# A change to a kernel

A Trainium2 kernel in raw Bass. Each change is traced through the code before it is run; then its result is given, and at the end why.

## The inputs

From the reference program:

~~~python
D_MODEL = 1024
BATCH = 1
SEQ = 256
DEPTH = 2
GRID_W = 64
CTX_LEN = 256
N_HEADS = 8
N_KV_HEADS = 2
HEAD_DIM = 128
Q_PER_KV = N_HEADS // N_KV_HEADS
ROPE_THETA = 10000.0
Q_BLOCK = 128
GLA_HEADS = 4
GLA_DK = D_MODEL // 2 // GLA_HEADS
GLA_DV = D_MODEL // GLA_HEADS
GLA_RANK = 16
GLA_TAU = 16.0
GLA_CHUNK = 64
CONV_CH = D_MODEL
CONV_WIDTH = 31
D_FF = -(-8 * D_MODEL // (3 * 256)) * 256
ALPHA = (2.0 * DEPTH) ** 0.25
BETA = (8.0 * DEPTH) ** -0.25
NORM_EPS = 1e-6
ATT_Q = N_HEADS * HEAD_DIM
ATT_KV = N_KV_HEADS * HEAD_DIM
GLA_K = GLA_HEADS * GLA_DK
GLA_V = GLA_HEADS * GLA_DV
N_BRANCH = 3
MEM_SPLITS = (ATT_KV, ATT_KV, GLA_K, GLA_V, 2 * GLA_RANK)
REST_SPLITS = (ATT_Q, GLA_K, GLA_V, 2 * CONV_CH, N_BRANCH * D_MODEL)
MEM_COLS = sum(MEM_SPLITS)
IN_COLS = MEM_COLS + sum(REST_SPLITS)
D_MIX = D_MODEL
N_MIXERS = 4
D_GROUP = D_MIX // N_MIXERS
MLA_HEADS = 4
MLA_Q_RANK = D_MODEL // 4
MLA_KV_RANK = D_MODEL // 8
MLA_NOPE = 64
MLA_ROPE = 32
CONV_WIDTH_2 = 3
def setup_inputs(seed=0):
    out = dict(first_inputs(seed))
    for name, value in second_inputs(seed + 1).items():
        if name != "x":
            out[name + "_2"] = value
    return out
def setup_inputs(seed=0):
    import zlib
    import numpy as np
    out = dict(_drawn_inputs(seed))
    spreads = {}
    factors = {'ctx': 4.276,
     'c_ctx': 3.286,
     'b_ada': 3.908,
     'q_norm': 38.585,
     'k_norm': 40.969,
     'gla_w_a2': 8.0,
     'gla_b_a': 5.518,
     'gla_norm': 58.639,
     'conv_b_dw': 8.0,
     'conv_ln_g': 35.425,
     'conv_ln_b': 30.262,
     'mla_q_norm_2': 3.652}
    for name, (base, spread) in spreads.items():
        noise = np.random.default_rng([zlib.crc32(name.encode()), seed]).standard_normal(out[name].shape)
        drawn = base * np.exp(spread * noise) if base else spread * noise
        out[name] = jnp.asarray(drawn.astype(out[name].dtype))
    for name, factor in factors.items():
        out[name] = (out[name] * factor).astype(out[name].dtype)
    return out
~~~

## The kernel

This version passes the check below. Parts that the changes do not touch are left out, as marked.

~~~python
import concourse.bass as bass
import numpy as np
from concourse import mybir
from concourse.alu_op_type import AluOpType as ALU
from contextlib import ExitStack
P = 128
D = 1024
KC = D // P
S = 256
QT = S // P
CTX, LAT = 0, 1
DEPTH = 2
# ... lines 13 to 16 left out
TAPS = 31
# ... lines 18 to 20 left out
HALF = FC // 2
LEVELS = (128, 64, 32, 16, 8, 4, 2, 1)
MH, NOPE, ROPE, MV = 4, 64, 32, 64
QK = NOPE + ROPE
SH, SHD = 4, 64
# ... lines 26 to 31 left out
SLOTS = 3
# ... lines 33 to 64 left out
    def up(self, name, k=1):
        self.of[name] = self.of.get(name, 0) + k
        return self.of[name]
    def at(self, name):
        return self.of.get(name, 0)
# ... lines 70 to 77 left out
    at = first + sum(counts[:stage])
# ... lines 79 to 89 left out
    return dict(zip((0, 2, 4), ada_units(l, s, HEAD_STAGE)))
def attention_fill(l, s):
    return woven([("go", c) for c in range(5, KC)] + [("gc", c) for c in range(KC)], ada_units(l, s, ATT_STAGE))
def gla_fill(l, s):
# ... lines 94 to 99 stand in the diff
PASSES = [(l, s) for l in range(DEPTH) for s in (CTX, LAT)]
def whole(l, s):
    return s == LAT or l < DEPTH - 1
IDLE = 10
# ... lines 104 to 106 left out
def gla_steps(l, s):
    steps = spread(gla_fill(l, s), STEPS)
    if s == CTX:
        for k, u in enumerate(STATE_UNITS):
# ... lines 111 to 118 left out
def program(nc, stream, first_in, rows_in, crow_in, ada_in, xt_in, cvec_in, vec1_in, vec2_in, glr_in, a2_in, const1_in, const2_in, small2_in, mask_in, out):
# ... lines 120 to 124 left out
    with ExitStack() as ctx:
# ... lines 126 to 133 left out
        h_hi = sb("h_hi", [P, KC, S], F32R)
        h_lo = sb("h_lo", [P, KC, S], F32R)
# ... lines 136 to 139 left out
        M = sb("M", [P, KC, S])
# ... lines 141 to 175 left out
        KG = view(arena, 16 * S, GH, S)
# ... lines 177 to 191 left out
        probs = view(arena, 48 * S, 2, 2 * S)
        probsT = view(arena, 52 * S, 2, 2 * QT, P)
# ... lines 194 to 211 left out
        w2 = {}
# ... lines 213 to 241 left out
        def v2(l, name, c=0):
            at = l * N_VEC2 + VEC2[name][0] + c
            return vec2[:, at:at + 1]
        lin = [ctx.enter_context(nc.psum_tensor(f"lin{i}", [P, 512], F32)) for i in range(4)]
        aux = [ctx.enter_context(nc.psum_tensor(f"aux{i}", [P, 512], F32)) for i in range(4)]
# ... lines 247 to 270 left out
        sems = {name: sem(name) for name in NAMES}
        block = ctx.enter_context(nc.Block())
        class Place:
# ... lines 274 to 280 left out
            def value(self, name, base):
                if self.turn is None or not self.per.get(name):
                    return base
                return self.turn * self.per[name] + base
            def up(self, name, k=1):
                return self.value(name, self.n.up(name, k))
            def now(self, name):
                return self.value(name, self.n.at(name))
# ... lines 289 to 333 left out
        def _(pe):
# ... lines 335 to 350 left out
                    pe.wait_ge(sems["lin_evac"], at.value("lin_evac", c - 4))
                return at.next_bank()
            def done(mm):
                mm.then_inc(sems["lin_done"], 1)
                tile_at[n.at("lin_done")] = max(at.tile, tile_at.get(n.at("lin_done") - 1, 0))
            def dense(hi, lo, ready=None, kcs=KC):
                o = bank()[:, 0:S]
                for k in range(kcs):
                    whi, wlo, first = weight()
                    if ready:
                        pe.wait_ge(sems[ready[0]], at.value(ready[0], ready[1] + k + 1))
                    used(pe.matmul(o, whi, hi[:, k, :], start=k == 0, stop=False), first)
                    pe.matmul(o, whi, lo[:, k, :], start=False, stop=False)
                    mm = pe.matmul(o, wlo, hi[:, k, :], start=False, stop=k == kcs - 1)
                done(mm)
# ... lines 366 to 432 left out
                    pe.wait_ge(sems["lin_evac"], at.value("lin_evac", n.at("lin_done")))
# ... lines 434 to 481 left out
            def attention(items, p_tile, pt_tile, fill, run):
                def scores(j):
                    qs, keys, _, _ = items[j]
                    if j >= 2:
                        pe.wait_ge(sems["p_ready"], at.value("p_ready", n.at("p_ready") + j - 1))
                    w = 2 * S // len(qs)
                    for g, q in enumerate(qs):
                        mm = pe.matmul(aux[j % 2][:, g * w:(g + 1) * w], q, keys, start=True, stop=True)
                    mm.then_inc(sems["s_done"], 1)
                def transposes(j):
                    pe.wait_ge(sems["pn_ready"], at.up("pn_ready"))
                    if j >= 1:
                        pe.wait_ge(sems["pt_ready"], pt0 + j)
                    for k in range(4):
                        mm = pe.transpose(aux[2][:, k * P:(k + 1) * P], p_tile[:, j % 2, k * P:(k + 1) * P], c1("ident"))
                    mm.then_inc(sems["pt_done"], 1)
                def values(j):
                    qs, _, vs, rows = items[j]
                    pe.wait_ge(sems["pt_ready"], pt0 + j + 1)
                    if j >= 1:
                        pe.wait_ge(sems["o_ready"], at.up("o_ready"))
                    per = 4 // len(qs)
                    for g in range(len(qs)):
                        for k in range(per):
                            mm = pe.matmul(aux[3][rows[0]:rows[1], g * P:(g + 1) * P], vs[k], pt_tile[:, j % 2, g * per + k, :],
                                           start=k == 0, stop=k == per - 1)
                    mm.then_inc(sems["o_done"], 1)
                pt0 = n.at("pt_ready")
                for j in range(len(items) + 3):
                    if j < len(items):
                        scores(j)
                    if 2 <= j < len(items) + 2:
                        transposes(j - 2)
                    if j >= 3:
                        values(j - 3)
                    if j < len(items):
                        for u in fill[j]:
                            run(u)
                n.up("pt_ready", len(items))
                n.up("p_ready", len(items))
                pe.wait_ge(sems["o_ready"], at.up("o_ready"))
# ... lines 523 to 528 left out
                    pe.wait_ge(sems["lin_evac"], at.value("lin_evac", n.at("lin_done")))
# ... lines 530 to 548 left out
            def gla(l, s):
                fill = gla_steps(l, s)
                a0 = n.at("a_copied")
                for j in range(STEPS):
# ... lines 553 to 557 left out
                    if j >= 2:
                        pe.wait_ge(sems["a_copied"], at.value("a_copied", a0 + j - 1))
                    if j < 2:
                        ks, qs = (0, P) if j == 0 else (P, 0)
# ... lines 562 to 580 left out
                pe.wait_ge(sems["a_copied"], at.value("a_copied", n.at("a_copied")))
# ... lines 582 to 593 left out
            def gla_memory(l, s):
                pe.wait_ge(sems["lin_evac"], at.value("lin_evac", n.at("lin_done")))
# ... lines 596 to 605 left out
            def heads_normed(heads, s, beside, run):
                pe.wait_ge(sems["row_ready"], at.up("row_ready"))
                q0, r0 = n.at("qk_normed"), n.at("qk_ready")
                for j in range(len(heads)):
                    if j >= 2:
                        pe.wait_ge(sems["qk_normed"], at.value("qk_normed", q0 + j - 1))
# ... lines 612 to 616 left out
                if s == LAT:
                    rotate(heads, len(heads) - 1, q0, r0)
                    n.up("qk_ready", len(heads))
                    pe.wait_ge(sems["qk_ready"], at.value("qk_ready", n.at("qk_ready")))
                n.up("qk_normed", len(heads))
                pe.wait_ge(sems["qk_normed"], at.value("qk_normed", n.at("qk_normed")))
            pe.wait_ge(sems["x_landed"], 2 * 16)
            for turn, (l, s) in enumerate(PASSES):
# ... lines 625 to 670 left out
                    pe.wait_ge(sems["lin_evac"], at.value("lin_evac", low_rank))
# ... lines 672 to 748 left out
                    if turn == 3:
                        pe.wait_ge(sems["sum_ready"], n.at("sum_ready"))
                        sum_to_mean()
                        variance(M)
# ... lines 753 to 756 left out
            for l in range(DEPTH):
                variance(M)
                keep_clock(IDLE)
                ready = "h_ready", n.at("h_ready")
                n.up("h_ready", KC)
# ... lines 762 to 768 stand in the diff
                        for k in range(2):
                            mm = pe.matmul(aux[0][:, 0:S], c1("mean256"), gate_buf[:, k, :], start=k == 0, stop=k == 1)
                        mm.then_inc(sems["var_done"], 1)
                        pe.matmul(aux[1][:, 0:S], c1("mean128"), y_buf[:, 0, :], start=True, stop=True).then_inc(sems["var_done"], 1)
                pe.wait_ge(sems["qk_normed"], at.up("qk_normed", 2))
                wuq = small2[:, l, 0:2 * MH * QK]
                wukv = small2[:, l, 2 * MH * QK:2 * MH * QK + MH * (NOPE + MV)]
                wpool = small2[:, l, 2 * MH * QK + MH * (NOPE + MV):N_SMALL2]
                for h in range(MH):
                    o = bank()
                    for k in range(2):
                        a = (k * MH + h) * QK
                        mm = pe.matmul(o[0:QK, 0:S], wuq[:, a:a + QK], w2["cq"][:, k, :], start=k == 0, stop=k == 1)
                    done(mm)
                for h in range(MH):
                    o = bank()
                    a = h * (NOPE + MV)
                    done(pe.matmul(o[0:NOPE, 0:S], wukv[:, a:a + NOPE], w2["ckv"][:, 0, :], start=True, stop=True))
                o = bank()
                vcols = wukv.rearrange("p (h e) -> p h e", h=MH)[:, :, NOPE:]
                for tt in range(QT):
                    mm = pe.matmul(o[:, tt * MH * MV:(tt + 1) * MH * MV], w2["ckv"][:, 0, tt * P:(tt + 1) * P], vcols,
                                   start=True, stop=True)
                done(mm)
                o = bank()
                for tt in range(QT):
# ... lines 795 to 801 stand in the diff
                    if h >= 1:
# ... lines 803 to 808 stand in the diff
                    done(pe.matmul(o[:, 0:S], wpool[:, c * P:(c + 1) * P], w2["pooled"][:, c, :], start=True, stop=True))
                pe.wait_ge(sems["qk_ready"], at.up("qk_ready", MH + 1))
                items = []
                for h in range(MH):
                    items.append(([w2["qh"][0:QK, h, qt * P:(qt + 1) * P] for qt in range(QT)], w2["kh"][0:QK, h, :],
                                  [w2["vm"][:, kt, h * MV:(h + 1) * MV] for kt in range(QT)], (64 * (h % 2), 64 * (h % 2) + 64)))
                for h in range(SH):
                    g, j = divmod(h, 2)
# ... lines 817 to 823 stand in the diff
                pe.wait_ge(sems["row_ready"], at.up("row_ready"))
                for h in range(4):
                    mm = spread_row(aux[1 + h // 2][:, h % 2 * S:h % 2 * S + S], h)
                    if h % 2:
# ... lines 828 to 830 left out
                for c in range(KC):
                    dense(s_hi, s_lo, ready if c == 0 else None)
                n.up("r_ready", KC)
                variance(M)
# ... lines 835 to 840 left out
        def _(act):
            at = Place()
            n = at.n
            def split_to(load):
                while at.split < load:
                    m = at.split
                    at.split += 1
                    slot, turn = m % SLOTS, m // SLOTS
                    add = 16 * (turn + 1)
                    act.wait_ge(landed[slot], add if at.turn is None else at.turn * (16 * HALF) + add)
                    if m - SLOTS >= at.tile_done // TILES:
                        act.wait_ge(sems["w_used"], at.value("w_used", m - SLOTS + 1))
                    for part in (slice(0, TILES * P // 2), slice(TILES * P // 2, TILES * P)):
                        act.activation(w_hi[:, slot, part], w_raw[:, slot, part], ACT.Copy).then_inc(sems["hi_ready"], 1)
            def arrived(tiles=KC):
# ... lines 856 to 858 left out
                act.wait_ge(sems["lin_done"], at.up("lin_done"))
# ... lines 860 to 862 left out
            def moved(ins):
                ins.then_inc(sems["lin_evac"], 1)
                split_to(at.tile // TILES + SLOTS)
            def step(ins):
                ins.then_inc(sems["act_step"], 1)
                act.wait_ge(sems["act_step"], n.up("act_step"))
            def warm():
                act.activation(small[:, 1, 14:15], c1("alpha")[:, 1:2], ACT.Sqrt)
            def root(b, rows=P, slot=0):
                act.wait_ge(sems["var_done"], at.up("var_done"))
                act.activation(std[0:rows, slot, :], b[0:rows, 0:S], ACT.Sqrt, bias=EPS).then_inc(sems["std_ready"], 1)
                n.up("std_ready")
            def squares(src, dst, ready=None, pieces=range(0, KC, 2)):
                for p in pieces:
                    if ready:
                        act.wait_ge(sems[ready], at.up(ready))
                    act.activation(dst[:, p:p + 2, :], src[:, p:p + 2, :], ACT.Square).then_inc(sems["sq_ready"], 1)
                    n.up("sq_ready")
# ... lines 881 to 893 left out
            def squares_behind(x, c, count):
                if c % 2 and c >= 3:
                    act.wait_ge(sems[count[0]], at.value(count[0], count[1] + c - 1))
                    squares(x, M, pieces=(c - 3,))
                if c == KC - 1:
                    act.wait_ge(sems[count[0]], at.value(count[0], count[1] + KC))
# ... lines 900 to 917 left out
            def buffered(c, name):
                if c >= 2:
                    act.wait_ge(sems[name], at.value(name, n.at(name) - KC + c - 1))
            def residual(gate, ahead=False, fill={}, squared=None):
                r0 = n.at("r_ready")
                n.up("r_ready", KC)
                for c in range(KC):
                    o = arrived()
                    if c >= 2:
                        act.wait_ge(sems["r_ready"], at.value("r_ready", r0 + c - 1))
# ... lines 928 to 944 left out
            def feed_forward(gate, squared=None, rows=False):
# ... lines 946 to 948 left out
                with act.Fori(0, 2) as i:
# ... lines 950 to 958 left out
                    if squared is not None:
                        act.wait_ge(sems["sq_ready"], at.value("sq_ready", n.at("sq_ready")))
                    at.bank = 0
                    act.wait_ge(sems["r_ready"], at.value("r_ready", n.at("r_ready")))
                    s0 = n.at("s_ready")
                    n.up("s_ready", HALF)
                    for c in range(HALF):
                        o = arrived()
                        if c >= 2:
                            act.wait_ge(sems["s_ready"], at.value("s_ready", s0 + c - 1))
# ... lines 969 to 974 left out
                    for c in range(KC):
                        o = arrived(HALF)
                        if c >= 2:
                            act.wait_ge(sems["r_ready"], at.value("r_ready", r0 + c - 1))
# ... lines 979 to 986 left out
            def attention(items, scale, p_tile, pt_tile, high, fill, run):
                def soft(j):
                    groups, _, sink, _ = items[j]
                    act.wait_ge(sems["nb_ready"], at.up("nb_ready"))
                    w = 2 * S // groups
                    st = small[:, j % 2, :]
                    if sink is not None:
                        for g in range(groups):
                            act.activation(st[:, 8 + g:9 + g], sink, ACT.Exp, bias=st[:, 2 + g:3 + g])
                    src = aux[j % 2] if scale is not None else w2["scores"][:, j % 2, :]
                    for g in range(groups):
                        ins = act.activation(p_tile[:, j % 2, g * w:(g + 1) * w], src[:, g * w:(g + 1) * w], ACT.Exp,
                                             scale=1.0 if scale is None else scale, bias=st[:, 2 + g:3 + g],
                                             accum_out=st[:, 4 + g:5 + g])
                    ins.then_inc(sems["p_ready"], 1)
                    n.up("p_ready")
                def move_probs(j):
                    act.wait_ge(sems["pt_done"], at.up("pt_done"))
                    act.activation(pt_tile[:, j % 2, :, :], aux[2][:, :].rearrange("p (a b) -> p a b", b=P), ACT.Copy).then_inc(sems["pt_ready"], 1)
                    n.up("pt_ready")
                def move_output(j):
                    groups, place, _, rows = items[j]
                    act.wait_ge(sems["o_done"], at.up("o_done"))
                    act.activation(place, aux[3][rows[0]:rows[1], 0:groups * P], ACT.Copy).then_inc(sems["o_hi" if high else "o_ready"], 1)
                    n.up("o_hi" if high else "o_ready")
                for j in range(len(items) + 3):
                    if 2 <= j < len(items) + 2:
                        move_probs(j - 2)
                    if j < len(items):
                        soft(j)
                    if j == len(items) and not high:
                        warm()
                    if j >= 3:
                        move_output(j - 3)
                    if j < len(items):
                        for u in fill[j]:
                            run(u)
                if high:
                    n.up("o_ready", len(items))
# ... lines 1026 to 1073 left out
            def softplus(l, beside):
                act.wait_ge(sems["lin_evac"], n.at("lin_evac"))
# ... lines 1076 to 1082 left out
            def gla(l, s):
# ... lines 1084 to 1093 left out
                act.wait_ge(sems["lin_evac"], n.at("lin_evac"))
                act.activation(rbuf, rbuf, ACT.Silu).then_inc(sems["silu_ready"], 1)
                act.activation(M[:, :, :], M[:, :, :], ACT.Sigmoid).then_inc(sems["silu_ready"], 1)
                warm()
                for h in range(GH):
                    o = arrived(0)
                    moved(act.activation(O[:, 2 * h:2 * h + 2, :], o[:, :].rearrange("p (c t) -> p c t", c=2), ACT.Copy))
                    act.wait_ge(sems["lin_evac"], n.at("lin_evac"))
# ... lines 1102 to 1117 left out
            def head(c, t, square=hsq):
                moved(act.activation(t, arrived()[:, 0:S], ACT.Copy))
                act.wait_ge(sems["lin_evac"], at.now("lin_evac"))
# ... lines 1121 to 1129 left out
            def first_chunks(c, k, scale):
                o = arrived(0)[:, 0:2 * k].rearrange("p (c s) -> p c s", s=2)
                act.activation(mod[:, 0, c:c + k, :], o, ACT.Copy, scale=scale).then_inc(sems["lin_evac"], 1)
# ... lines 1133 to 1146 left out
            for turn, (l, s) in enumerate(PASSES):
# ... lines 1148 to 1218 left out
                    act.wait_ge(sems["lin_evac"], n.at("lin_evac"))
# ... lines 1220 to 1265 left out
            for l in range(DEPTH):
                rms()
                high_parts()
                def move(dst, rows=(0, P), scale=1.0, tiles=KC):
                    o = arrived(tiles)
                    src = o[rows[0]:rows[1], 0:dst.free_size()]
                    if len(dst.shape) == 3:
                        src = src.rearrange("p (a b) -> p a b", a=dst.shape[1])
                    moved(act.activation(dst, src, ACT.Copy, scale=scale))
                for c in range(2):
                    move(w2["cq"][:, c, :])
                move(w2["ckv"][:, 0, :])
                move(w2["kr"][NOPE:QK, 0, :], (NOPE, QK))
                act.wait_ge(sems["lin_evac"], n.at("lin_evac"))
                act.wait_ge(sems["r_ready"], n.at("r_ready"))
                act.activation(gate_buf[:, :, :], w2["cq"][:, :, :], ACT.Square).then_inc(sems["sq_ready"], 1)
                n.up("sq_ready")
# ... lines 1283 to 1310 stand in the diff
                    items.append((QT, w2["mx"][r:r + 64, h // 2, :], None, (r, r + 64)))
# ... lines 1312 to 1319 stand in the diff
                high_parts(src=w2["mx"], dst=s_hi)
                n.up("s_ready", KC)
                residual(None, squared=x)
                rms()
# ... lines 1324 to 1329 left out
        def _(dve):
            at = Place()
            n = at.n
            def step(ins):
                ins.then_inc(sems["dve_step"], 1)
                dve.wait_ge(sems["dve_step"], at.up("dve_step"))
            low_next = [0]
            def lows(load):
                for m in range(low_next[0], load):
                    dve.wait_ge(sems["hi_ready"], at.value("hi_ready", 2 * m + 2))
# ... lines 1340 to 1342 left out
            def lows_for(k):
                lows(tile_at[n.at("lin_evac") + k] // TILES + SLOTS - 1)
            def evac(k=1):
                lows_for(k)
                return at.up("lin_evac", k)
            def over(t, k):
                return t.unsqueeze(1).broadcast_to([t.shape[0], k, t.shape[1]])
            def inverse(b, rows=P, slot=0, name="dve_step"):
# ... lines 1351 to 1355 left out
                dve.scalar_tensor_tensor(r, t, 1.5, r, ALU.add, ALU.mult).then_inc(sems[name], 1)
                n.up(name)
                dve.wait_ge(sems[name], at.now(name))
# ... lines 1359 to 1366 left out
            def low_part(c, shift, src=W, high=h_hi, lo=h_lo, name="h_ready"):
                dve.wait_ge(sems["hi_part"], at.up("hi_part"))
                hi = high[:, c, :].bitcast(F32)
                if shift:
                    dve.scalar_tensor_tensor(lo[:, c, :], src[:, c, :], shift(c), hi, ALU.add, ALU.subtract).then_inc(sems[name], 1)
# ... lines 1372 to 1381 left out
            def modulated(l, x, s, shift, scale):
                centre(x, W)
                inverse(aux[1])
                dve.wait_ge(sems["xc_ready"], at.now("xc_ready"))
                to_h(W, lambda c: mod[:, l, scale + c, s:s + 1], lambda c: mod[:, l, shift + c, s:s + 1])
            def scaled(buf, g, name="t_ready", inverted=False):
                if not inverted:
                    inverse(aux[1])
                dve.wait_ge(sems["xc_ready"], at.now("xc_ready"))
                for c in range(KC):
                    scale_chunk(buf, g, c, buf, name)
            def post(l, x, g, beside=None):
                centre(x, W)
                if beside:
                    beside()
                    dve.wait_ge(sems["early_ready"], at.now("early_ready"))
# ... lines 1398 to 1403 left out
            def merge_chunk(c, gate, first=False):
                if first:
                    dve.tensor_tensor(M[:, c, :], gate, y_buf[:, c % 2, :], ALU.mult).then_inc(sems["m_ready"], 1)
                    n.up("m_ready")
                else:
                    step(dve.tensor_tensor(y_buf[:, c % 2, :], gate, y_buf[:, c % 2, :], ALU.mult))
                    dve.tensor_tensor(M[:, c, :], M[:, c, :], y_buf[:, c % 2, :], ALU.add).then_inc(sems["m_ready"], 1)
                    n.up("m_ready")
            def residual(x, alpha, means, early=None):
                for c in range(KC):
                    dve.wait_ge(sems["lin_evac"], evac())
# ... lines 1415 to 1417 left out
                    if means and c >= 1:
                        dve.wait_ge(sems["r_ready"], at.now("r_ready"))
                        ins = dve.tensor_tensor(std[:, 1, :], std[:, 1, :] if c > 1 else x[:, 0, :], x[:, c, :], ALU.add)
# ... lines 1421 to 1434 left out
            def row_bias():
                dve.wait_ge(sems["row_used"], 2 * ROW_ITEMS + 1)
                for st, count in ((LAT, ROW_LAT), (CTX, ROW_CTX)):
                    for c in range(0, count, KC):
# ... lines 1439 to 1441 left out
                        ins = dve.scalar_tensor_tensor(m, m, 1.0 if c // KC in (1, 4) else 0.0, b, ALU.add, ALU.add)
                step(ins)
            def feed_forward(x, scaled, rows=False):
# ... lines 1445 to 1448 left out
                with dve.Fori(0, 2) as i:
                    at.enter(i, dve_step=2 * HALF + (KC - 2) * scaled)
                    low_first = low_next[0]
                    for c in range(HALF):
                        dve.wait_ge(sems["lin_evac"], evac(2))
# ... lines 1454 to 1458 left out
                    dve.wait_ge(sems["r_ready"], at.now("r_ready"))
# ... lines 1460 to 1464 left out
                dve.wait_ge(sems["r_ready"], at.now("r_ready"))
            PARTS = 6
            CONV_PIECES, PIECE = KC // 2 * PARTS, (TAPS - 1) // PARTS
            def convolve(l, piece, y0):
                q, part = divmod(piece, PARTS)
                if part == 0:
                    dve.wait_ge(sems["y_ready"], y0 + 2 * q + 2)
                    for c in (2 * q, 2 * q + 1):
                        dve.tensor_scalar(CV[:, c, :], YP[:, c, 0:S], v1(l, "conv_w", c * TAPS), v1(l, "conv_b", c),
                                          ALU.mult, ALU.add).then_inc(sems["dve_step"], 1)
                        n.up("dve_step")
                for tap in range(1 + part * PIECE, 1 + (part + 1) * PIECE):
                    for c in (2 * q, 2 * q + 1):
                        dve.wait_ge(sems["dve_step"], n.at("dve_step") - 1)
                        dve.scalar_tensor_tensor(CV[:, c, :], YP[:, c, tap:tap + S], v1(l, "conv_w", c * TAPS + tap), CV[:, c, :],
                                                 ALU.mult, ALU.add).then_inc(sems["dve_step"], 1)
                        n.up("dve_step")
            def attention(items, scale, p_tile, high, fill, run):
                def top(j):
                    groups, bias, sink, qk_scale, _ = items[j]
                    dve.wait_ge(sems["s_done"], at.up("s_done"))
                    st = small[:, j % 2, :]
                    src = aux[j % 2][:, :]
                    if scale is None:
                        src = w2["scores"][:, j % 2, :]
                        step(dve.scalar_tensor_tensor(src, aux[j % 2][:, :], qk_scale, bias, ALU.mult, ALU.add))
                    step(dve.reduce_max(st[:, 0:groups], src.rearrange("p (g k) -> p g k", g=groups), AXX))
                    if sink is not None:
                        dve.tensor_scalar(st[:, 2:2 + groups], st[:, 0:groups], sink, -1.0, ALU.max, ALU.mult).then_inc(sems["nb_ready"], 1)
                        n.up("nb_ready")
                    else:
                        dve.tensor_scalar(st[:, 2:2 + groups], st[:, 0:groups], -1.0 if scale is None else -scale, None, ALU.mult).then_inc(sems["nb_ready"], 1)
                        n.up("nb_ready")
                def normalise(j):
                    groups, _, sink, _, _ = items[j]
                    dve.wait_ge(sems["p_ready"], at.up("p_ready"))
                    w = 2 * S // groups
                    st = small[:, j % 2, :]
                    if sink is not None:
                        step(dve.tensor_tensor(st[:, 4:4 + groups], st[:, 4:4 + groups], st[:, 8:8 + groups], ALU.add))
                    step(dve.reciprocal(st[:, 6:6 + groups], st[:, 4:4 + groups]))
                    for g in range(groups):
                        p = p_tile[:, j % 2, g * w:(g + 1) * w]
                        ins = dve.tensor_scalar(p, p, st[:, 6 + g:7 + g], None, ALU.mult)
                    ins.then_inc(sems["pn_ready"], 1)
                    n.up("pn_ready")
                def low(j):
                    groups, _, _, _, (hi, lo) = items[j]
                    dve.wait_ge(sems["o_hi"], at.up("o_hi"))
                    dve.tensor_tensor(lo, aux[3][:, 0:groups * P], hi.bitcast(F32), ALU.subtract).then_inc(sems["o_ready"], 1)
                    n.up("o_ready")
                for j in range(len(items) + 3):
                    if j < len(items):
                        top(j)
                    if 1 <= j < len(items) + 1:
                        normalise(j - 1)
                    if high and j >= 3:
                        low(j - 3)
                    if j < len(items):
                        for u in fill[j]:
                            run(u)
# ... lines 1526 to 1532 left out
                    dve.wait_ge(sems["lin_evac"], pending[k - 1][2])
# ... lines 1534 to 1543 left out
                    dve.wait_ge(sems["lin_evac"], evac())
# ... lines 1545 to 1550 left out
            def hat_differences(s, d):
                if s == CTX:
                    a = S - 1 if d == 0 else 0
                    b = B[:, d * GH:(d + 1) * GH, :]
                    ins = dve.tensor_tensor(HAT[:, :, d, :], b[:, :, a:a + 1].broadcast_to([P, GH, S]), b, ALU.subtract)
# ... lines 1556 to 1576 left out
            def gla(l, s):
# ... lines 1578 to 1599 left out
                def decay(j):
# ... lines 1601 to 1604 left out
                    kl, kr = halves(KG, half)
# ... lines 1606 to 1608 left out
                def place(j):
                    pair = [aux[2 * (j % 2)], aux[2 * (j % 2) + 1]]
                    dve.wait_ge(sems["gram_done"], g0 + j + 1)
                    if j < 2:
                        kt, qs = (0, P) if j == 0 else (1, 0)
# ... lines 1614 to 1652 left out
            def first_group(g):
                c, k = FIRST_GROUPS[g]
                dve.wait_ge(group_landed[g], 16)
                for kc in range(KC):
                    for st, part in enumerate(first_parts[g]):
# ... lines 1658 to 1660 left out
                        else:
                            dve.wait_ge(sems["dve_step"], n.at("dve_step") - (1 if kc < KC - 1 or st == 0 else 0))
                            ins = dve.scalar_tensor_tensor(part, w, by, part, ALU.mult, ALU.add)
# ... lines 1664 to 1668 left out
            def first_modulated():
# ... lines 1670 to 1682 left out
                dve.wait_ge(sems["xc_ready"], at.now("xc_ready"))
                to_h(W, lambda c: mod[:, 0, 8 + c, 0:1], lambda c: mod[:, 0, c, 0:1])
            for turn, (l, s) in enumerate(PASSES):
# ... lines 1686 to 1695 left out
                    def heads_normed(heads, beside):
# ... lines 1697 to 1702 left out
                        def rotated(j):
# ... lines 1704 to 1708 left out
                            dve.tensor_tensor(t, t, tmp[:, :], ALU.add).then_inc(sems["qk_ready"], 1)
                            n.up("qk_ready")
                            dve.wait_ge(sems["qk_ready"], at.now("qk_ready"))
# ... lines 1712 to 1734 left out
                    y0, pieces = n.at("y_ready"), iter(range(CONV_PIECES))
                    for c in range(KC):
                        dve.wait_ge(sems["lin_evac"], evac(2))
# ... lines 1738 to 1798 left out
                    dve.wait_ge(sems["dve_step"], at.now("dve_step"))
                    dve.tensor_copy(small[:, 0, 15:16], CV[:, 0, 0:1]).then_inc(sems["conv_done"], 1)
                    modulation()
                    for c in range(KC):
                        dve.wait_ge(sems["lin_evac"], evac(2))
                        dve.wait_ge(sems["m_ready"], at.now("m_ready"))
# ... lines 1805 to 1807 left out
                        if c == 4:
                            inverse(aux[1])
                            dve.wait_ge(sems["xc_ready"], at.now("xc_ready"))
# ... lines 1811 to 1819 left out
                    for c in range(KC):
                        dve.wait_ge(sems["lin_evac"], evac())
                        merge_chunk(c, gbuf[:, c, :])
                        dve.wait_ge(sems["m_ready"], at.now("m_ready"))
# ... lines 1824 to 1850 left out
            for l in range(DEPTH):
                rms(lambda c: v2(l, "attn_norm", c))
                dve.memset(w2["zp"][:, :, 0:2], 0.0)
                step(dve.memset(w2["up"][:, :, 0:16], 0.0))
                lows_for(8)
                inverse(aux[0], slot=0)
                for c in range(2):
                    ins = dve.scalar_tensor_tensor(w2["cq"][:, c, :], w2["cq"][:, c, :], v2(l, "q_norm", c), rstd[:, :], ALU.mult, ALU.mult)
                ins.then_inc(sems["qk_normed"], 1)
                n.up("qk_normed")
                dve.wait_ge(sems["qk_normed"], at.now("qk_normed"))
# ... lines 1862 to 1875 stand in the diff
                    ins = dve.tensor_tensor(w2["pooled"][r:r + 64, c, :], w2[f"p{window}"][r:r + 64, c, 16:], ic[r:r + 64, c, :], ALU.mult)
# ... lines 1877 to 1893 stand in the diff
                step(dve.tensor_tensor(tmp[NOPE:QK, :], aux[2][NOPE:QK, 0:S], sin[NOPE:QK, :], ALU.mult))
                dve.tensor_tensor(w2["kh"][NOPE:QK, :, :], over(kr, MH), over(tmp[NOPE:QK, :], MH), ALU.add).then_inc(sems["qk_ready"], 1)
                n.up("qk_ready")
                dve.wait_ge(sems["qk_ready"], at.now("qk_ready"))
                for h in range(MH):
                    dve.wait_ge(sems["rot_done"], at.up("rot_done"))
                    q, t = w2["qh"][0:QK, h, :], tmp[0:QK, :]
                    step(dve.tensor_tensor(q, q, cos[0:QK, :], ALU.mult))
                    step(dve.tensor_tensor(t, aux[2 + (h + 1) % 2][0:QK, 0:S], sin[0:QK, :], ALU.mult))
# ... lines 1903 to 1908 stand in the diff
                window = c2("window").rearrange("p (h k) -> p h k", h=SH)
                for h in range(MH):
# ... lines 1911 to 1917 stand in the diff
                for c in range(KC):
                    g, y = c // 2, w2["mx"][:, c, :]
                    dve.scalar_tensor_tensor(y, y, v2(l, "mix_norm", c), aux[1 + g // 2][:, g % 2 * S:g % 2 * S + S],
                                             ALU.mult, ALU.mult).then_inc(sems["t_ready"], 1)
                    n.up("t_ready")
                    if c >= 1:
                        low_part(c - 1, None, w2["mx"], s_hi, s_lo, "s_ready")
                low_part(KC - 1, None, w2["mx"], s_hi, s_lo, "s_ready")
                residual(x, 1.0, False)
                dve.wait_ge(sems["r_ready"], at.now("r_ready"))
                rms(lambda c: v2(l, "ffn_norm", c))
                feed_forward(x, False)
            inverse(aux[1])
            for c in range(KC):
                g = vec2[:, DEPTH * N_VEC2 + c:DEPTH * N_VEC2 + c + 1]
                ins = dve.scalar_tensor_tensor(W[:, c, :], x[:, c, :], g, rstd[:, :], ALU.mult, ALU.mult)
            ins.then_inc(sems["fin_ready"], 1)
            n.up("fin_ready")
def tiles(w):
    k, m = w.shape
    return w.reshape(k // P, P, m // P, P).transpose(2, 0, 1, 3)
# ... lines 1939 to 1946 left out
def half_tiles(gate, up, down):
    both, parts, cut = paired(gate, up), [], HALF * P
    for i in range(2):
        parts += [both[i * HALF:(i + 1) * HALF], tiles(down[i * cut:(i + 1) * cut])]
    return parts
def first_stack_tiles(layers):
    parts = []
    none = np.zeros((2 * GH, 0, P, P), np.float32)
    for l, w in enumerate(layers):
# ... lines 1956 to 1961 left out
        for s in (CTX, LAT):
# ... lines 1963 to 1965 left out
            parts += [paired(ca, cg), tiles(kg), tiles(qg)] + chunks["vg"]
            parts += [unit(*u) for step in gla_steps(l, s) for u in step]
            parts += [tiles(k), tiles(q), token_tiles(v), unit("go", 0)]
            parts += [unit(*u) for u in [*head_fill().values()] + attention_fill(l, s)]
            parts += [paired(g_att, w["w_att_o"]), tiles(w["w_conv_o"])]
            parts += [tiles(w["w_out"])]
            parts += half_tiles(w["w_ff_gate"], w["w_ff_up"], w["w_ff_down"])
    return [p.reshape(-1, P, P) for p in parts]
def second_stack_tiles(w):
    cq, ckv, kr, gb, gc, uc, up, qs, ks, vs = np.split(
        w["w_in"], np.cumsum([256, 128, 32, 256, 256, 256, 256, 256, 128]), axis=1)
# ... lines 1977 to 1983 stand in the diff
def constants():
    eye = np.eye(P, dtype=np.float32)
    c = {"ident": eye}
    for m in (1024, 256, 128):
# ... lines 1988 to 2032 left out
def kernel(**x):
# ... lines 2034 to 2040 left out
    for l in range(DEPTH):
# ... lines 2042 to 2047 left out
        conv_w = x["conv_w_dw"][l].reshape(TAPS, KC, P).transpose(2, 1, 0).reshape(P, -1)
# ... lines 2049 to 2090 left out
~~~

## The check

Each version is built for the chip and then run in the instruction-level simulator with its race detector on. The run must end, and the outputs must be finite and agree with the reference within bounds. A version can fail by a data race, a semaphore race, a deadlock, NaN or inf, wrong values, a read of memory that it has not written, or a refusal by the build. The simulator fills memory that was never written with NaN and refuses most reads of bytes that still belong to an earlier tile.

## Change 1, to the kernel above

~~~diff
--- before.py
+++ after.py
@@ -94,6 +94,7 @@
     return woven([(kind, c) for c in range(KC) for kind in ("r", "gg")], ada_units(l, s, GLA_STAGE))
 def out_fill(l, s):
     return dict(zip((1, 2, 4, 5), ada_units(l, s, OUT_STAGE)))
+SECOND_FILL = [[("gc", 1)] if j == 0 else [("gb", j // 2 - 1)] if j in (2, 4) else [] for j in range(MH + SH)]
 def norm_fill(l, s):
     return ada_units(l, s, NORM_STAGE)
 STEPS = 2 * len(LEVELS) + 1
@@ -762,7 +763,7 @@
                 dense_together(2, ready)
                 dense(h_hi, h_lo)
                 dense(h_hi, h_lo)
-                for c in range(12):
+                for c in range(6):
                     dense(h_hi, h_lo)
                     if c == 3:
                         pe.wait_ge(sems["sq_ready"], at.up("sq_ready", 2))
@@ -795,7 +796,9 @@
                     mm = pe.transpose(o[:, tt * P:(tt + 1) * P], w2["vf"][:, tt * P:(tt + 1) * P], c1("ident"))
                 done(mm)
                 rot = c2("rot")
-                pe.wait_ge(sems["lin_evac"], at.value("lin_evac", n.at("lin_done")))
+                projected = n.at("lin_done")
+                dense(h_hi, h_lo)
+                pe.wait_ge(sems["lin_evac"], projected)
                 pe.matmul(aux[2][NOPE:QK, 0:S], rot[NOPE:QK, NOPE:QK], w2["kr"][NOPE:QK, 0, :], start=True, stop=True
                           ).then_inc(sems["rot_done"], 1)
                 for h in range(MH):
@@ -803,6 +806,8 @@
                         pe.wait_ge(sems["qk_ready"], at.value("qk_ready", n.at("qk_ready") + h))
                     pe.matmul(aux[2 + (h + 1) % 2][0:QK, 0:S], rot[0:QK, 0:QK], w2["qh"][0:QK, h, :], start=True, stop=True
                               ).then_inc(sems["rot_done"], 1)
+                    if h in (0, 2):
+                        dense(h_hi, h_lo)
                 pe.wait_ge(sems["pooled_ready"], at.up("pooled_ready"))
                 for c in range(2):
                     o = bank()
@@ -817,7 +822,7 @@
                     items.append(([w2["qs"][64 * g:64 * g + 64, j, qt * P:(qt + 1) * P] for qt in range(QT)],
                                   w2["ks"][64 * g:64 * g + 64, 0, :],
                                   [w2["vs"][:, kt, g * SHD:(g + 1) * SHD] for kt in range(QT)], (64 * (h % 2), 64 * (h % 2) + 64)))
-                attention(items, w2["probs"], w2["probsT"], [[]] * len(items), None)
+                attention(items, w2["probs"], w2["probsT"], SECOND_FILL, lambda u: dense(h_hi, h_lo))
                 pe.wait_ge(sems["sq_ready"], at.up("sq_ready", 4))
                 head_rows([("head256", c // 2, M[:, c, :]) for c in range(KC)])
                 keep_clock(IDLE // 2)
@@ -1283,28 +1288,26 @@
                 act.activation(y_buf[:, 0, :], w2["ckv"][:, 0, :], ACT.Square).then_inc(sems["sq_ready"], 1)
                 n.up("sq_ready")
                 move(w2["vf"])
-                for name in ("uc", "gc", "gb"):
-                    for c in range(2):
-                        move(w2[name][:, c, :])
-                    if name == "uc":
-                        move(w2["up"][:, 0, 16:])
-                        root(aux[0], slot=0)
-                        root(aux[1], slot=1)
-                        move(w2["up"][:, 1, 16:])
                 for c in range(2):
                     move(w2["qs"][:, c, :])
                 move(w2["ks"][:, 0, :])
+                move(w2["up"][:, 0, 16:])
+                root(aux[0], slot=0)
+                root(aux[1], slot=1)
+                move(w2["up"][:, 1, 16:])
                 for h in range(MH):
                     move(w2["qh"][0:QK, h, :], (0, QK), tiles=0)
                 for h in range(MH):
                     move(w2["kh"][0:NOPE, h, :], (0, NOPE), tiles=0)
                 move(w2["vm"][:, :, :], tiles=0)
                 move(w2["vs"][:, :, :], tiles=0)
+                move(w2["uc"][:, 0, :])
+                move(w2["uc"][:, 1, :])
+                move(w2["gc"][:, 0, :])
                 for c in range(2):
                     move(w2["mx"][:, 4 + c, :], scale=v2(l, "pool_scale", c), tiles=0)
-                act.wait_ge(sems["yb_ready"], l + 1)
                 act.wait_ge(sems["lin_evac"], n.at("lin_evac"))
-                squares(w2["mx"], M, pieces=(2, 4))
+                squares(w2["mx"], M, pieces=(4,))
                 items = []
                 for h in range(MH):
                     r = 64 * (h % 2)
@@ -1312,8 +1315,13 @@
                 for h in range(SH):
                     r = 64 * (h % 2)
                     items.append((QT, w2["mx"][r:r + 64, 6 + h // 2, :], v2(l, "sinks", h), (r, r + 64)))
-                attention(items, None, w2["probs"], w2["probsT"], False, [[]] * len(items), None)
-                act.wait_ge(sems["yb_ready"], l + 1)
+                def second(u):
+                    if u is None:
+                        act.wait_ge(sems["yb_ready"], l + 1)
+                        squares(w2["mx"], M, pieces=(2,))
+                    else:
+                        move(w2[u[0]][:, u[1], :])
+                attention(items, None, w2["probs"], w2["probsT"], False, SECOND_FILL[:-1] + [[None]], second)
                 act.wait_ge(sems["o_ready"], n.at("o_ready"))
                 squares(w2["mx"], M, pieces=(0, 6))
                 root(aux[0], ROWS)
@@ -1862,14 +1870,13 @@
                 inverse(aux[1], slot=1)
                 dve.scalar_tensor_tensor(w2["ckv"][:, 0, :], w2["ckv"][:, 0, :], v2(l, "kv_norm"), rstd[:, :], ALU.mult, ALU.mult).then_inc(sems["qk_normed"], 1)
                 n.up("qk_normed")
-                dve.wait_ge(sems["lin_evac"], evac(9))
+                dve.wait_ge(sems["lin_evac"], evac(10))
                 prev, e = w2["up"], 16 + S
                 for i, window in enumerate(POOLS):
                     cur = w2[f"p{window}"]
                     lo, sh = window - 1, window // 2
                     step(dve.tensor_tensor(cur[:, :, lo:e], prev[:, :, lo:e], prev[:, :, lo - sh:e - sh], ALU.add))
                     prev = cur
-                lows_for(2)
                 ic = c2("inv_count").rearrange("p (c t) -> p c t", c=2)
                 for i, window in enumerate(POOLS):
                     c, r = i // 2, 64 * (i % 2)
@@ -1877,17 +1884,9 @@
                 step(ins)
                 dve.tensor_tensor(w2["pooled"][:, :, :], w2["pooled"][:, :, :], w2["up"][:, :, 16:], ALU.subtract).then_inc(sems["pooled_ready"], 1)
                 n.up("pooled_ready")
-                dve.wait_ge(sems["lin_evac"], evac(4))
-                step(dve.tensor_tensor(w2["zp"][:, :, 2:], w2["gc"][:, :, :], w2["uc"][:, :, :], ALU.mult))
-                for c in range(2):
-                    y = w2["uc"][:, c, :]
-                    step(dve.tensor_scalar(y, w2["zp"][:, c, 0:S], v2(l, "conv_w", c), None, ALU.mult))
-                    for t in (1, 2):
-                        step(dve.scalar_tensor_tensor(y, w2["zp"][:, c, t:t + S], v2(l, "conv_w", 2 * t + c), y, ALU.mult, ALU.add))
-                dve.tensor_tensor(w2["mx"][:, 2:4, :], w2["uc"][:, :, :], w2["gb"][:, :, :], ALU.mult).then_inc(sems["yb_ready"], 1)
-                n.up("yb_ready")
+                lows_for(2 * MH + 2 + 1)
                 cos, sin = c2("cos"), c2("sin")
-                dve.wait_ge(sems["lin_evac"], evac(3 + 2 * MH + 2))
+                dve.wait_ge(sems["lin_evac"], at.up("lin_evac", 2 * MH + 2))
                 dve.wait_ge(sems["rot_done"], at.up("rot_done"))
                 kr = w2["kr"][NOPE:QK, 0, :]
                 step(dve.tensor_tensor(kr, kr, cos[NOPE:QK, :], ALU.mult))
@@ -1903,6 +1902,9 @@
                     dve.tensor_tensor(q, q, t, ALU.add).then_inc(sems["qk_ready"], 1)
                     n.up("qk_ready")
                     dve.wait_ge(sems["qk_ready"], at.now("qk_ready"))
+                    if h == 1:
+                        lows_for(2)
+                evac(3)
                 n.up("lin_evac", 2)
                 items = []
                 causal = c2("causal")
@@ -1911,7 +1913,26 @@
                     items.append((QT, causal, None, float(QK) ** -0.5, None))
                 for h in range(SH):
                     items.append((QT, window[:, h, :], v2(l, "sinks", h), float(SHD) ** -0.5, None))
-                attention(items, None, w2["probs"], False, [[]] * len(items), None)
+                def conv_chunk(c):
+                    y = w2["uc"][:, c, :]
+                    step(dve.tensor_scalar(y, w2["zp"][:, c, 0:S], v2(l, "conv_w", c), None, ALU.mult))
+                    for t in (1, 2):
+                        step(dve.scalar_tensor_tensor(y, w2["zp"][:, c, t:t + S], v2(l, "conv_w", 2 * t + c), y, ALU.mult, ALU.add))
+                def second(u):
+                    if u == ("conv", 0):
+                        dve.wait_ge(sems["lin_evac"], at.now("lin_evac"))
+                        step(dve.tensor_tensor(w2["zp"][:, :, 2:], w2["gc"][:, :, :], w2["uc"][:, :, :], ALU.mult))
+                        conv_chunk(0)
+                    elif u == ("conv", 1):
+                        conv_chunk(1)
+                    elif u == ("conv", 2):
+                        dve.wait_ge(sems["lin_evac"], at.now("lin_evac"))
+                        dve.tensor_tensor(w2["mx"][:, 2:4, :], w2["uc"][:, :, :], w2["gb"][:, :, :], ALU.mult).then_inc(sems["yb_ready"], 1)
+                        n.up("yb_ready")
+                    else:
+                        evac()
+                attention(items, None, w2["probs"], False,
+                          [[("conv", j // 2)] if j in (1, 3, 5) else u for j, u in enumerate(SECOND_FILL)], second)
                 dve.wait_ge(sems["yb_ready"], at.now("yb_ready"))
                 inverse(aux[0], ROWS, name="row_ready")
                 dve.wait_ge(sems["spread_done"], at.up("spread_done", 2))
@@ -1977,7 +1998,7 @@
     kr = np.pad(kr, ((0, 0), (NOPE, P - QK)))
     qs = qs.reshape(D, 2, 2, SHD).transpose(0, 2, 1, 3).reshape(D, SH * SHD)
     gate, upw = np.split(w["w_gate_up"], 2, axis=1)
-    parts = [tiles(x) for x in (cq, ckv, kr, vs, uc, up, gc, gb, qs, ks, w["w_o"])] + half_tiles(gate, upw, w["w_down"])
+    parts = [tiles(x) for x in (cq, ckv, kr, vs, qs, ks, up, uc, gc, gb, w["w_o"])] + half_tiles(gate, upw, w["w_down"])
     return [p.reshape(-1, P, P) for p in parts]
 def columns(*vectors):
     return np.concatenate([v.reshape(-1, P).T for v in vectors], 1)
~~~

### Trace

1. Hunks in order.
- `SECOND_FILL`: 8 lists; j=0 gives `("gc",1)`, j=2 `("gb",0)`, j=4 `("gb",1)`, the rest empty.
- PE: 12 dense calls become 6. One dense goes before the `kr` rotation and one after each of the rotations h=0 and h=2. Attention gets a fill of three. The `lin_evac` wait uses the saved `projected`.
- ACT: new move order. `squares` of `M` is split into (4), (2) and (0,6). The `yb_ready` wait moves into fill j=7, and three moves enter attention.
- DVE: `evac(9)` becomes `evac(10)`, the conv block moves into attention, and the `lows_for`/`evac` counts change.
- Host: the tile order becomes cq, ckv, kr, vs, qs, ks, up, uc, gc, gb, w_o.

2. Order of products. Let L be `lin_evac` at layer start.
- PE: cq 1-2, ckv 3, kr 4, six more 5-10, four qh 11-14, four kh 15-18, vm 19, vs 20, dense 21, dense 22 (after h=0), dense 23 (after h=2), pooled 24-25, fills 26, 27, 28.
- ACT: vf 5, qs 6-7, ks 8, up0 9, up1 10, qh, kh, vm, vs 11-20, uc0 21, uc1 22, gc0 23, mx 24-25, gc1 26, gb0 27, gb1 28.
- Host tiles give vs 5, qs 6-7, ks 8, up 9-10, uc 21-22, gc 23 and 26, gb 27-28.
All three agree, so the banks, which both sides rotate once per product, agree too. The old total was 4+12+10+2 = 28, the same.

3. DVE counts: `evac(10)` gives 10, `at.up("lin_evac", 10)` gives 20, `evac(3)` 23, `n.up(...,2)` 25, and three `evac()` calls 28. The old sum was 9+4+13+2 = 28. `residual` starts from the same count.

4. Is `up` complete when pooling reads it? up1 is product 10, and `dve.wait_ge(sems["lin_evac"], evac(10))` covers it.

5. Does `root` after up0 hang? It used to follow product 8, matching `lows_for(8)`; now it follows product 9. TILES follows from the feed-forward: 11·16+11·8 = 264 tiles per half against 3·11 = 33 loads, so 8 tiles per load, one load per dense. Number the loads so that uc0 is load 0 and up1 is load -1. `lows_for(8)` makes low parts for loads below T8/8+2, which is below 0. That includes -2 (up0) and -1 (up1). PE can finish both before DVE leaves `inverse`. The variance matmuls follow dense c=3 (ks, product 8), ahead of up0, so both `root` calls get `var_done`.

6. Weight pipeline afterwards. ACT splits ahead with `split_to(at.tile // TILES + SLOTS)`.
- `evac(10)`: lows below 2. The hi of load 1 comes after ACT move 9.
- `lows_for(11)`: product 21, lows below 3. The hi of 2 comes after move 10, which needs load -1 used.
- PE dense 21 and 22 use loads 0 and 1; both are ready. Dense 23 uses load 2; ready.
- After h=1, `lows_for(2)`: lows below 4. The hi of 3 comes after move 21, which needs only dense 21; that precedes every rotation.
- `evac(3)`: lows below 5. The hi of 4 comes after move 22, and dense 22 follows rotation h=0.
If a raw slot is reloaded only once the low part three loads back is made (those lines are left out), load 3 needs low 0, load 4 low 1, load 5 low 2. Each is made earlier on DVE. No cycle.

7. Fills. PE j=0: gc1 is load 3, gb0 load 4, both below 5. gb1 is load 5. DVE `evac()` at j=0 goes below 6 and needs the hi of 5 from move 23. At j=2 it goes below 7 and needs the hi of 6 from move 26, which is ACT's j=0 fill, fed by PE's j=0 fill behind `scores(0)`. At j=4 it needs hi 7 from move 27. ACT reaches that at j=2, after `soft(2)`, whose `nb_ready` DVE gave in `top(2)`. PE's j=2 fill follows `transposes(0)`, whose `pn_ready` comes from `normalise(0)` at DVE j=1. All dependencies point backwards.

8. Bank waits: dense 21 waits for 17 evacuations, 26 for 22, 28 for 24. All lie before the moves that depend on them.

9. `projected` is L+20, saved before dense 21. The rotations read `kr` and `qh` (products 4, 11-14). Scores read `kh`, `qs`, `ks`, and values read `vm`, `vs`; all are at or below 20. A plain wait is equal to `at.value` where `turn` is None, and this code stands outside the half loop. The rotated parts are covered by `qk_ready` MH+1.

10. Conv. At j=1 DVE waits for `at.now("lin_evac")` = L+26, so uc0, uc1, gc0 and gc1 are written. The `zp` product is stepped; `conv_chunk(0)` overwrites only `uc[:,0]` after it. j=3 does chunk 1. At j=5 the count is L+28, so both `gb` halves have landed, and each last conv write was stepped. ACT move 28 is in its j=4 fill, after `move_output(1)`. PE's j=4 work needs `normalise(2)` from DVE j=3 and nothing from DVE j=5. It closes.

11. Removed waits. ACT no longer holds for `yb_ready` before `squares(...(4,))`; that reads only mx 4-5, its own writes, closed by its `lin_evac` wait. mx 2-3 is read at j=7 after `act.wait_ge(sems["yb_ready"], l + 1)`, incremented at DVE j=5. `sq_ready` gets 1+1+2 = 4, which PE expects. `SECOND_FILL[:-1] + [[None]]` has length 8.

12. Later writers. Layer 1's `uc`, `gc` and `gb` moves come after ACT's `yb_ready` wait of layer 0, whose increment follows DVE's reads. `h_hi` and `h_lo` are read by PE up to product 28; printed writers come only after attention. They are own allocations, and attention does not write them.

13. Do `uc`, `gc`, `gb` or `zp` share bytes with `scores`, `probs` or `probsT`? Formerly the conv operands were dead before attention; now they live to j=5. The `w2` views (lines 213 to 241) are left out, so this remains open. Sharing with `p*`, `pooled`, `qh` or `kh` is unlikely, since the former order already kept those alive together without a wait between.

14. Operands: the new ops are existing SBUF multiplies and PSUM-to-SBUF Copy on ACT, all legal. PE dense writes only `lin` banks while attention's own steps on DVE and ACT read `aux`, so those share no bank; ACT's moves read the `lin` banks after their `lin_done` waits, and PE waits for `lin_evac` before it reuses one.

15. Weighing: order, counts, load look-ahead and sums all close. The riskiest new access is DVE's read of `gc`/`uc` inside attention while ACT moves products, closed by the L+26 and L+28 waits. The only remainder is hidden aliasing of the `w2` views. The forecast is a pass.

Verdict before the run: it passes the check (chance of passing: 82 in 100).

### Result

The version passed the check. It also gave the right result on a Trainium2 chip.

## Why change 1 passed

A near version deadlocked:

~~~text
DeadlockException: Deadlock detected!
simulate(): machine quiescent with 28 timeline(s) still parked — deadlock:
  core 0 I-15406: parked on SemWait { wait: SyncWait { sync_type: semaphore, id: 152, ant_name: Some("p_ready"), wait_mode: sem_ge_imm, wait_value: Some(41), wait_reg: None }, receive_overhead_ns: 29 }
  core 0 I-23136: parked on SemWait { wait: SyncWait { sync_type: semaphore, id: 172, ant_name: Some("yb_ready"), wait_mode: sem_ge_imm, wait_value: Some(1), wait_reg: None }, receive_overhead_ns: 4 }
[cut]
~~~

From that version to this one:

~~~diff
--- before.py
+++ after.py
@@ -1309,7 +1309,4 @@
                 act.wait_ge(sems["lin_evac"], n.at("lin_evac"))
                 squares(w2["mx"], M, pieces=(4,))
-                act.wait_ge(sems["yb_ready"], l + 1)
-                act.wait_ge(sems["lin_evac"], n.at("lin_evac"))
-                squares(w2["mx"], M, pieces=(2, 4))
                 items = []
                 for h in range(MH):
~~~

The riskiest point is where ACT waits for the convolution branch. The change moves DVE's `yb_ready` increment into DVE's fill at j=5 of `attention`. DVE gets there only after `dve.wait_ge(sems["p_ready"], at.up("p_ready"))` in `normalise(0)` to `normalise(4)`, and ACT gives those counts in `soft`. ACT must therefore enter `attention` without waiting for `yb_ready`.

The passing version does: before it come only a `lin_evac` wait and `squares(w2["mx"], M, pieces=(4,))`, which reads ACT's own moves. `act.wait_ge(sems["yb_ready"], l + 1)` stands in the `u is None` branch, at j=7, after `soft(7)`. DVE's j=5 needs `soft(4)` and the moves of the fills up to j=4, all earlier on ACT.

The near version keeps `act.wait_ge(sems["yb_ready"], l + 1)` ahead of `items`. Its message shows I-23136 parked on `yb_ready` 1, which fits ACT at l = 0. I-15406 is parked on `p_ready` 41. That is likely PE in `scores(2)`, since PE's stream is written before ACT's and the number is below I-23136; DVE's `normalise(0)` waits for the same first count. The message names no engine, and most of it is cut. Each side waits for what the other gives later.

The rule comes from the code's wait order and each engine's in-order stream; the two waits printed in the message fit the cycle. The deleted block's extra `sq_ready` counts were never reached.

The trace in hindsight. Step 11 decided it, together with 7 and 10. Step 11 puts the `yb_ready` increment at DVE j=5 and ACT's wait at j=7; steps 7 and 10 show that the fills before it draw only on earlier work. The recount agrees: 28 products, waits at L+26 and L+28, and 1+1+2 = 4 `sq_ready` counts. Step 11 did not say that the wait had to leave the place before `attention`, which the near version shows. Step 13 rested on the left-out `w2` views; the simulator run reported no race there and the chip's result was right. Step 6's raw-slot reload was a guess at left-out lines; no deadlock appeared.

To carry over. When a producer's work is moved into a loop that trades semaphores with another engine, check that the engine waiting for it does so only after every increment the producer needs first.
